# A change to a kernel

A Trainium2 kernel in raw Bass. Each change is traced through the code before it is run; then its result is given, and at the end why.

## The inputs

From the reference program:

~~~python
D_MODEL = 1024
BATCH = 1
SEQ = 256
DEPTH = 2
EPS = 1e-6
HG_HEADS = 4
HG_HEAD_DIM = 128
HG_DIM = HG_HEADS * HG_HEAD_DIM
GLA_HEADS = 4
GLA_DK = 64
GLA_DV = 128
GLA_KDIM = GLA_HEADS * GLA_DK
GLA_VDIM = GLA_HEADS * GLA_DV
GLA_RANK = 16
GLA_TAU = 16.0
LA_CHUNK = 64
NSA_HEADS = 8
NSA_KV_GROUPS = 2
NSA_REP = NSA_HEADS // NSA_KV_GROUPS
NSA_DH = 64
NSA_DIM = NSA_HEADS * NSA_DH
NSA_KV_DIM = NSA_KV_GROUPS * NSA_DH
CMP_STRIDE = 16
CMP_BLK = 2 * CMP_STRIDE
CMP_HID = 128
SLC_BLK = 64
N_SEL = 16
WIN = 512
Q_BLOCK = 128
ROPE_THETA = 500000.0
ROT_DIM = NSA_DH // 4
N_BRANCH = 3
FF_DIM = ((8 * D_MODEL // 3 + 255) // 256) * 256
IN_SPLITS = (HG_DIM, HG_DIM, HG_DIM, HG_DIM,
             GLA_KDIM, GLA_KDIM, GLA_VDIM, GLA_RANK, GLA_VDIM,
             NSA_DIM, NSA_KV_DIM, NSA_KV_DIM, NSA_KV_DIM, NSA_KV_DIM, NSA_KV_DIM, NSA_KV_DIM,
             3 * NSA_HEADS,
             N_BRANCH * D_MODEL)
IN_COLS = sum(IN_SPLITS)
CHUNK = 64
N_ODD = DEPTH // 2
def setup_inputs(seed=0):
    out = dict(first_inputs(seed))
    for name, value in second_inputs(seed + 1).items():
        if name != "x":
            out[name + "_2"] = value
    return out
def setup_inputs(seed=0):
    import zlib
    import numpy as np
    out = dict(_drawn_inputs(seed))
    spreads = {}
    factors = {'hg_lb': 2.908,
     'hg_norm_g': 4.204,
     'gla_norm_g': 3.474,
     'cmp_pos_k': 22.271,
     'pool_scale_2': 3.583,
     'rel_bias_2': 4.864,
     'ssm_conv_b_2': 5.849,
     'ssm_D_2': 3.702,
     'ssm_norm_w_2': 3.419,
     'moe_b_group_2': 17.644,
     'moe_b_expert_2': 22.626,
     'cmp_pos_v': 2.886,
     'norm2_g': 3.132}
    for name, (base, spread) in spreads.items():
        noise = np.random.default_rng([zlib.crc32(name.encode()), seed]).standard_normal(out[name].shape)
        drawn = base * np.exp(spread * noise) if base else spread * noise
        out[name] = __import__('jax').numpy.asarray(drawn.astype(out[name].dtype))
    for name, factor in factors.items():
        out[name] = (out[name] * factor).astype(out[name].dtype)
    return out
~~~

## The kernel

This version passes the check below. Parts that the changes do not touch are left out, as marked.

~~~python
from contextlib import ExitStack
import numpy as np
import concourse.bass as bass
from concourse import mybir
ALU = mybir.AluOpType
ACT = mybir.ActivationFunctionType
F32 = mybir.dt.float32
U32 = mybir.dt.uint32
AX_X = mybir.AxisListType.X
P = 128
T = 256
TT = T // P
D = 1024
KD = D // P
# ... lines 15 to 18 left out
BLOCKS = 8
UNIT = BLOCKS * P
RING = 4
BANK = 512
HG_H, HG_D = 4, 128
GLA_H, GLA_DK, GLA_DV, GLA_RANK = 4, 64, 128, 16
GLA_TAU = 16.0
NSA_H, NSA_G, NSA_DH = 8, 2, 64
CMP_STRIDE, CMP_BLK, CMP_HID = 16, 32, 128
NCMP = T // CMP_STRIDE - 1
ROT = NSA_DH // 4
THETA = 500000.0
N_BR = 3
FF = 2816
KF = FF // P
LEVELS = 7
CHUNK = 64
POOL_WINDOWS = (2, 4, 8, 16)
ATT_H, ATT_DH = 8, 64
REL = 256
SSM_IN = 2048
KS = SSM_IN // P
SSM_H, SSM_P, SSM_G, SSM_N, SSM_CONV = 32, 64, 8, 128, 4
KX = (SSM_IN + 2 * SSM_G * SSM_N) // P
E_G, E_PER = 4, 8
E_N = E_G * E_PER
RT = E_G + E_N
def columns(spec):
    at, out = 0, {}
# ... lines 48 to 51 left out
CONST, N_CONST = columns([
# ... lines 53 to 66 left out
IN_AT = {}
# ... lines 68 to 74 left out
UNITS1 = [("hf", 4), ("hq", 4), ("hi", 4), ("hog", 4), ("gq", 2), ("gk", 2), ("gv", 4), ("misc", 1), ("gog", 4),
          ("nkc", 2), ("nvc", 2), ("nks", 2), ("nkw", 2), ("nq", 4), ("nvsw", 2), ("w1k", 2), ("w1v", 2),
# ... lines 77 to 83 stand in the diff
    k, n = w.shape
    return w.reshape(k // P, P, n // P, P).transpose(2, 0, 1, 3).reshape(-1, P, P)
# ... lines 86 to 91 stand in the diff
    return np.broadcast_to(v.reshape(1, -1), (P, v.size))
def pack(spec, total, parts, dtype=np.float32):
    out = np.zeros((P, total), dtype)
    for name, a in parts.items():
        at, n = spec[name]
# ... lines 97 to 100 left out
def stream_hybrid(w_in, w1k, w1v, br_hg, br_gla, br_nsa, w_out, wg, wu, wd):
    def cols(name):
        at, n = IN_AT[name]
        return w_in[:, at:at + n]
    def twice(name):
        w = cols(name).reshape(D, NSA_G, 1, NSA_DH)
        return np.concatenate([w, w], axis=2).reshape(D, 2 * P)
    feature = lambda w: units_of(weight_blocks(w))
    misc = np.zeros((D, P), w_in.dtype)
# ... lines 110 to 112 left out
    mgate, mix = feature(cols("mgate")), []
    for b, w in enumerate((br_hg, br_gla, br_nsa)):
# ... lines 115 to 124 stand in the diff
    for name, n in UNITS1:
# ... lines 126 to 137 stand in the diff
    s_, t_ = i[:, None], i[None, :]
    upper = (s_ <= t_).astype(np.float32)
    ones = np.ones((P, P), np.float32)
    zeros = np.zeros((P, P), np.float32)
    rot = np.zeros((P, P), np.float32)
    half = ROT // 2
    for base in (0, NSA_DH):
# ... lines 145 to 152 left out
    for base in (0, NSA_DH):
# ... lines 154 to 158 left out
    count = np.stack([w / np.minimum(np.arange(16) + 1, w) for w in POOL_WINDOWS]).astype(np.float32)
# ... lines 160 to 175 left out
        self.sem, self.n, self.base = sem, 0, 0
# ... lines 177 to 181 left out
        self.eng, self.count = eng, count
# ... lines 183 to 187 left out
        self.dram, self.raw, self.high, self.low, self.raw_full = dram, raw, high, low, raw_full
        self.unit_done, self.high_done, self.split = unit_done, high_done, split
        self.place, self.loads, self.base, self.limit = 0, [0] * RING, 0, None
    def load(self, sp, index, slot):
        src = self.dram[index, :, :] if isinstance(index, int) else \
            self.dram[bass.ds(index, 1), :, :].rearrange("o p n -> p (o n)")
        sp.dma_start(self.raw[:, slot, :], src).then_inc(self.raw_full[slot], 16)
    def round_high(self, act, slot):
        return act.copy(self.high[:, slot, :], self.raw[:, slot, :])
    def take_low(self, dve, slot):
        return dve.tensor_tensor(self.low[:, slot, :], self.raw[:, slot, :], self.high[:, slot, :].bitcast(F32),
                                 ALU.subtract)
    def claim(self, n):
        return Units(self, n)
class Units:
    def __init__(self, ring, n):
        self.ring, self.first, self.n = ring, ring.place, n
        self.done0, self.split0, self.high0 = ring.unit_done.n, ring.split.n, ring.high_done.n
# ... lines 206 to 210 left out
        self.more = [ring.limit is None or self.first + i + RING < ring.limit for i in range(n)]
# ... lines 212 to 214 left out
        ring.split.n += n
        ring.high_done.n += n
# ... lines 217 to 224 stand in the diff
            s = (self.first + i) % RING
            act.wait_ge(*self.done(i))
            act.wait_ge(self.ring.raw_full[s], 16 * self.turn[i])
            self.ring.round_high(act, s).then_inc(self.ring.high_done.sem, 1)
    def vector(self, dve, i):
        if self.more[i]:
            dve.wait_ge(self.ring.high_done.sem, self.high0 + i + 1)
            self.ring.take_low(dve, (self.first + i) % RING).then_inc(self.ring.split.sem, 1)
    def sync(self, sp, which=None):
        for i in range(self.n) if which is None else which:
            if self.load_more[i]:
                sp.wait_ge(self.ring.split.sem, self.split0 + i + 1)
                self.ring.load(sp, self.ring.base + (self.first + i + 2 * RING), (self.first + i) % RING)
def three_products(pe, out, stationary, moving, start, stop, **more):
    (sh, sl), (mh, ml) = stationary, moving
    pe.matmul(out, sh, mh, start=start, stop=False, **more)
    pe.matmul(out, sl, mh, start=False, stop=False, **more)
    return pe.matmul(out, sh, ml, start=False, stop=stop, **more)
class Product:
    def __init__(self, units, block0, tiles, kt, banks, token_major=False):
        self.units, self.block0, self.kt, self.banks, self.token_major = units, block0, kt, banks, token_major
# ... lines 246 to 255 left out
    def units_of(self, j):
        lo = self.block0 + 2 * j * self.kt
        hi = lo + self.pairs[j][3] * self.kt
        return range(lo // BLOCKS, hi // BLOCKS)
# ... lines 260 to 268 left out
    def tensor(self, pe, x, j):
        b, before, done, tiles = self.pairs[j]
        if before:
            pe.wait_ge(self.banks.read[b], before)
        blk = self.block0 + 2 * j * self.kt
# ... lines 274 to 288 stand in the diff
                    high, low = self.units.arrived(pe, blk // BLOCKS)
                at = blk % BLOCKS * P
                ins = three_products(pe, self.banks.ps[:, b, m * T:(m + 1) * T], (high[:, at:at + P], low[:, at:at + P]),
                                     (xh[:, k, :], xl[:, k, :]), k == 0, k == self.kt - 1)
                if blk % BLOCKS == BLOCKS - 1:
                    ins.then_inc(self.units.ring.unit_done.sem, 1)
                elif m == tiles - 1 and k == self.kt - 1:
                    ins.then_inc(self.banks.done.sem, 1)
# ... lines 297 to 299 left out
        self.ps, self.read, self.done, self.n = ps, read, done, n
# ... lines 301 to 306 left out
def hybrid_and_moe(nc, stream, const_in, par1_in, lb_in, par2_in, ada_in, c_in, bias_in, x_in, out):
    with ExitStack() as everywhere:
# ... lines 309 to 314 left out
        def sb(name, shape, scope=everywhere, dt=F32):
            return scope.enter_context(nc.sbuf_tensor(name, shape, dt))
        ps = everywhere.enter_context(nc.psum_tensor("ps", [P, 8, BANK], F32))
        raw = sb("raw", [P, RING, UNIT])
        high = sb("high", [P, RING, UNIT], dt=F32R)
        low = sb("low", [P, RING, UNIT], dt=F32R)
        const = sb("const", [P, N_CONST])
        par1 = sb("par1", [P, N_PAR1])
# ... lines 323 to 328 left out
        sq = sb("sq", [P, KD, T])
        stat = sb("stat", [P, 4, T])
        small = sb("small", [P, 2, 8])
# ... lines 332 to 340 left out
        ident, ones = C("ident"), C("ones")
        ring = Ring(stream, raw, high, low, [sem(f"raw_full{i}") for i in range(RING)], signal("unit_done"),
                    signal("high_done"), signal("unit_split"))
        banks = Banks(ps, [sem(f"bank_read{i}") for i in range(4)], signal("bank_done"), 4)
# ... lines 345 to 347 left out
        dve_step, act_step, pool_step = signal("dve_step"), signal("act_step"), signal("pool_step")
        squares, summed, variance, deviation = (signal(n) for n in ("squares", "summed", "variance", "deviation"))
        to_pe, to_pe2, to_act, to_act2, to_dve, to_dve2, to_pool = (
            signal(n) for n in ("for_tensor", "for_tensor2", "for_scalar", "for_scalar2", "for_vector",
                                "for_vector2", "for_gpsimd"))
# ... lines 353 to 358 left out
        def tell(ins, count):
            return ins.then_inc(count.sem, count.one())
# ... lines 361 to 376 left out
                def _(sp):
                    for s in range(RING):
                        sp.wait_ge(ring.raw_full[s], 16 * (ring.loads[s] + 1))
            with new_block() as block:
                @block.sync
                def _(sp):
                    for s in range(RING):
                        sp.sem_clear(ring.raw_full[s])
            with new_block() as block:
                @block.sync
                def _(sp):
                    for s in range(RING):
                        sp.sem_inc(ring.raw_full[s], 16)
                    sp.sem_inc(ring.high_done.sem, RING)
                    sp.sem_inc(ring.split.sem, RING)
# ... lines 392 to 411 left out
            def _(dve):
                for s in range(RING):
                    dve.wait_ge(ring.high_done.sem, s + 1)
                    ring.take_low(dve, s).then_inc(ring.split.sem, 1)
        ring.loads = [1] * RING
        ring.high_done.n = ring.split.n = RING
# ... lines 418 to 459 left out
        def residual_product(n_units, kt, x, gate=None, mods=None):
# ... lines 461 to 467 left out
                def _(sp):
                    for i in range(n_units):
                        if mods is not None:
                            mods.sync(sp, IN_SWIGLU + i)
                        w.sync(sp, [i])
                @block.tensor
                def _(pe):
                    for j in range(KD // 2):
                        prod.tensor(pe, x, j)
                @block.scalar
                def _(act):
                    for i in range(n_units):
                        w.scalar(act, i)
# ... lines 481 to 506 left out
        branches = ExitStack()
        hf = sb("hf", [P, HG_H, T], branches)
        hq = sb("hq", [P, HG_H, T], branches)
        hk = sb("hk", [P, HG_H, T], branches)
        hv = sb("hv", [P, TT, 512], branches)
        hog = sb("hog", [P, 4, T], branches)
        gq = sb("gq", [P, 2, T], branches)
        gk = sb("gk", [P, 2, T], branches)
# ... lines 515 to 521 stand in the diff
        vc = sb("vc", [P, 2, T], branches)
        vsw = sb("vsw", [P, TT, 2 * P], branches)
        yh = sb("yh", [P, 3, 4, T], branches, F32R)
        yl = sb("yl", [P, 3, 4, T], branches, F32R)
        W = sb("W", [P, 3, 4 * T], branches)
        scores = sb("scores", [P, 8, P], branches)
        cross = sb("cross", [P, 4, P], branches)
        with new_block() as block:
            @block.sync
            def _(sp):
                sp.dma_start(lb[:, :], lb_in).then_inc(loaded, 16)
                sp.wait_ge(loaded, 16 * 4)
# ... lines 534 to 549 left out
            def _(act):
                act.wait_ge(to_act.sem, to_act.base + 1)
                act.activation(lbw[:, 3, :], lbw[:, 1, :], ACT.Exp)
                tell(act.activation(lbw[:, 4, :], lbw[:, 2, :], ACT.Exp), to_dve)
                act.wait_ge(to_act.sem, to_act.base + 2)
                tell(act.activation(lbw[:, 0, :], lbw[:, 5, :], ACT.Ln), to_dve)
        class Projections:
            def __init__(self):
# ... lines 558 to 564 stand in the diff
            def take(self, n):
                self.mine = range(self.mine.stop, self.mine.stop + n)
                return self.mine
            def units(self, p):
# ... lines 569 to 572 left out
            def tensor(self, pe, p):
                _, prod, j = self.pairs[p]
                prod.tensor(pe, h, j)
            def scalar(self, act, p):
# ... lines 577 to 580 left out
                if name in ("hq", "hog", "gog"):
                    dst = {"hq": hq, "hog": hog, "gog": gog}[name]
                    acc = prod.wait(act, j)
                    act.activation(dst[:, 2 * j:2 * j + 2, :], acc.rearrange("p (m t) -> p m t", m=2), ACT.Silu) \
                        .then_inc(prod.read(j), 1)
                self.w.scalar(act, units[-1])
            def vector(self, dve, p):
                name, prod, j = self.pairs[p]
                units = self.units(p)
                for i in units[:-1]:
                    self.w.vector(dve, i)
                if name not in ("hq", "hog", "gog"):
# ... lines 593 to 600 stand in the diff
                        dst = {"hi": hv, "gv": gv, "nvsw": vsw}[name]
                        ins = dve.tensor_copy(dst[:, :, j * 2 * P:(j + 1) * 2 * P], acc3)
# ... lines 603 to 606 left out
                    ins.then_inc(prod.read(j), 1)
# ... lines 608 to 612 left out
                def _(sp):
                    proj.sync(sp)
                @block.tensor
                def _(pe):
                    for p in mine:
                        proj.tensor(pe, p)
                @block.scalar
                def _(act):
                    for p in mine:
                        proj.scalar(act, p)
                @block.vector
                def _(dve):
                    for p in mine:
                        proj.vector(dve, p)
# ... lines 627 to 635 left out
        def prepare_hgrn(layer, proj, n):
# ... lines 637 to 639 left out
            with new_block() as block:
                @block.sync
                def _(sp):
                    proj.sync(sp)
                @block.tensor
                def _(pe):
                    for p in mine:
                        proj.tensor(pe, p)
# ... lines 648 to 670 left out
                def _(act):
                    log_sigmoid_tail(act, dist, (to_act.sem, to_act.base + 1), to_dve)
                    proj.scalar(act, mine[0])
                    act.wait_ge(to_act.sem, to_act.base + 2)
                    act.activation(flat(hk[:, :, :]), flat(hk[:, :, :]), ACT.Exp)
                    log_sigmoid_tail(act, dist, (to_act.sem, to_act.base + 3), to_dve)
                    for p in mine[1:]:
                        proj.scalar(act, p)
        def prepare_gla(proj, n):
            mine = proj.take(n)
            with new_block() as block:
                @block.sync
                def _(sp):
                    proj.sync(sp)
# ... lines 685 to 695 stand in the diff
                    tell(ins, to_dve)
                @block.vector
# ... lines 698 to 704 stand in the diff
                    for m in range(2):
# ... lines 706 to 714 left out
                def _(act):
                    for p in mine:
                        proj.scalar(act, p)
                    log_sigmoid_tail(act, W[:, 2, 0:2 * T], (to_act.sem, to_act.base + 1), to_dve2)
# ... lines 719 to 737 left out
                def _(sp):
                    proj.sync(sp)
# ... lines 740 to 747 left out
                    def halves(a, lv):
                        m = 1 << lv
                        v4 = a.rearrange("p (n two m) -> p n two m", two=2, m=m)
                        return v4[:, :, 0, :], v4[:, :, 1, :]
# ... lines 752 to 875 left out
        def attention(block, items, q_of, k_of, add_of, weight_of, small, prob, turned, values, act_after,
# ... lines 877 to 932 left out
            def _(act):
                def exponentials(i):
                    s = small[:, i % 2, :]
                    act.wait_ge(to_act.sem, to_act.base + i + 1)
# ... lines 937 to 948 left out
        cstat = sb("cstat", [P, 4, 16], branches)
# ... lines 950 to 957 stand in the diff
                def _(pe):
                    for j in range(5):
                        if j == 4:
                            pe.wait_ge(to_pe.sem, to_pe.base + 1)
# ... lines 962 to 964 left out
                def _(dve):
                    done = InOrder(dve, dve_step)
                    cos, sin = (C(n).unsqueeze(1).broadcast_to([P, 2, T]) for n in ("cos", "sin"))
                    for j in range(5):
# ... lines 969 to 973 left out
                        if j == 0:
                            tell(ins, to_pe)
# ... lines 976 to 986 stand in the diff
                    w.sync(sp)
# ... lines 988 to 1008 stand in the diff
                    for i in range(4):
                        dve.tensor_copy(vcm[32 * i:32 * i + NCMP, :], ps[32 * i:32 * i + NCMP, 7, 0:NSA_G * NSA_DH])
                @block.tensor
                def _(pe):
# ... lines 1013 to 1032 stand in the diff
                        for g in range(NSA_G):
                            ins = pe.matmul(ps[32 * i:32 * i + NCMP, 7, g * NSA_DH:(g + 1) * NSA_DH],
                                            hid[:, 1, g * NCMP:(g + 1) * NCMP], P1("w2_v"), start=True, stop=True,
                                            tile_position=(0, 32 * i))
# ... lines 1037 to 1055 stand in the diff
            lo = h % 2 * NSA_DH
            return buf[lo:lo + NSA_DH, h // 2, t * P:(t + 1) * P]
# ... lines 1058 to 1106 left out
                def _(act):
                    act.wait_ge(to_act.sem, to_act.base + 1)
                    tell(act.activation(W[:, 1, 0:BANK], W[:, 1, 0:BANK], ACT.Exp, scale=NSA_DH ** -0.5), to_dve)
# ... lines 1110 to 1157 left out
                def _(sp):
                    w.sync(sp)
# ... lines 1160 to 1197 left out
                def _(act):
                    for c in range(KD // 2):
                        tell(act.copy(hh[:, 2 * c:2 * c + 2, :], x[:, 2 * c:2 * c + 2, :]), to_dve)
                @block.vector
                def _(dve):
                    for c in range(KD // 2):
                        low_half(dve, c, x)
# ... lines 1205 to 1207 left out
        ADA = 6 * KD
# ... lines 1209 to 1250 left out
                def _(sp):
                    for i in range(w.n):
                        mods.sync(sp, min(i // 4 * 3 + min(i % 4, 2), IN_SWIGLU))
                        w.sync(sp, [i])
                @block.tensor
                def _(pe):
                    for j in range(KF):
                        prod.tensor(pe, h, j)
# ... lines 1259 to 1289 left out
                def _(sp):
                    w.sync(sp)
# ... lines 1292 to 1298 left out
                def _(act):
                    for i in range(w.n):
                        w.scalar(act, i)
                @block.vector
                def _(dve):
                    for i in range(w.n):
                        w.vector(dve, i)
# ... lines 1306 to 1311 left out
                def _(act):
                    act.dma_start(par1[:, :], par1_in[bass.ds(layer, 1), :, :].rearrange("o p n -> p (o n)")) \
                        .then_inc(par_loaded, 16)
                    act.wait_ge(par_loaded, 16)
# ... lines 1316 to 1343 left out
        ring.place, ring.base, ring.limit = 0, DEPTH * N_U1, N_U2
# ... lines 1345 to 1372 left out
            bias = sb("bias", [P, ATT_H, 3 * P], pa)
# ... lines 1374 to 1379 left out
                def _(sp):
                    w.sync(sp)
                @block.tensor
                def _(pe):
                    for prod in prods:
                        for j in range(2):
                            prod.tensor(pe, h, j)
# ... lines 1387 to 1422 left out
                        done(dve.tensor_tensor(mean[:, 0, d, 0:16], win[:, 0:16], C("count", 16 * d, 16), ALU.mult))
# ... lines 1424 to 1435 left out
                def _(act):
                    for d in range(4):
                        act.wait_ge(to_act.sem, to_act.base + d + 1)
                        tell(act.copy(cath[:, d, :], mean[:, 0, d, :]), to_dve)
# ... lines 1440 to 1539 left out
        hidden_done, silu_done, column_ready, product_step, weighed, hidden_high = (
            signal(n) for n in ("hidden_done", "silu_done", "combine_columns_ready", "silu_times_up",
                                "hidden_weighed", "hidden_high"))
# ... lines 1543 to 1556 stand in the diff
                return not isinstance(i, int) or first + i * per + k + ahead * RING < ring.limit
            with new_block() as block:
                @block.sync
                def _(sp):
                    def turn(i):
# ... lines 1562 to 1582 stand in the diff
                                pe.wait_ge(column_ready.sem, i + (col0 + 2))
                            for t in range(TT):
# ... lines 1585 to 1676 stand in the diff
            inner = mb.enter_context(ExitStack())
# ... lines 1678 to 1692 left out
                def _(sp):
                    w.sync(sp)
                @block.tensor
                def _(pe):
                    for j in range(24):
                        prod.tensor(pe, h, j)
# ... lines 1699 to 1751 left out
                def _(act):
                    log_sigmoid_tail(act, soft[:, :], (to_act.sem, to_act.base + 1), to_dve2)
                    tell(act.activation(acs[:, 0, :], P2("a_log"), ACT.Exp), to_dve2)
# ... lines 1755 to 1863 left out
                def _(act):
                    for h in range(SSM_H):
                        act.wait_ge(seg_ready.sem, seg_ready.base + h + 1)
                        tell(act.activation(seg[:, h % 4, :], seg[:, h % 4, :], ACT.Exp), exp_done)
# ... lines 1868 to 1904 left out
                def _(act):
                    for c in range(4):
                        tell(act.copy(zh[:, 4 * c:4 * c + 4, :], z[:, 4 * c:4 * c + 4, :]), to_dve)
# ... lines 1908 to 1929 left out
            def _(sp):
                sp.dma_start(out, xT[:, :, :]).then_inc(stored, 16)
                sp.wait_ge(stored, 16)
def kernel(x, norm1_g, w_in, hg_lb, hg_norm_g, gla_w2, gla_b, gla_norm_g, cmp_pos_k, cmp_pos_v,
# ... lines 1934 to 1940 left out
    A = np.asarray
    fc = lambda v: feature_columns(A(v))
    units = []
    for l in range(DEPTH):
        units += stream_hybrid(*(A(w[l]) for w in (w_in, cmp_w1_k, cmp_w1_v, w_br_hg, w_br_gla, w_br_nsa, w_out,
                                                   w_ffn_gate, w_ffn_up, w_ffn_down)))
# ... lines 1947 to 1953 stand in the diff
    def pos(v):
        return A(v).reshape(-1, 2, NSA_DH).transpose(1, 2, 0).reshape(P, -1)
    par1 = np.stack([pack(PAR1, N_PAR1, {
# ... lines 1957 to 1987 left out
~~~

## The check

Each version is built for the chip and then run in the instruction-level simulator with its race detector on. The run must end, and the outputs must be finite and agree with the reference within bounds. A version can fail by a data race, a semaphore race, a deadlock, NaN or inf, wrong values, a read of memory that it has not written, or a refusal by the build. The simulator fills memory that was never written with NaN and refuses most reads of bytes that still belong to an earlier tile.

## Change 1, to the kernel above

~~~diff
--- before.py
+++ after.py
@@ -77,7 +77,7 @@
           ("mix", 36), ("w_out", 8), ("ffn_gu", 44), ("ffn_d", 22), ("filler", 3)]
 N_U1 = sum(n for _, n in UNITS1)
 assert N_U1 % RING == 0
-UNITS2 = [("mix_in", 16), ("mix_out", 8), ("moe0", 96), ("ssm_in", 48), ("ssm_out", 16), ("moe1", 96)]
+UNITS2 = [("mix_in", 16), ("mix_out", 8), ("moe0", 97), ("ssm_in", 48), ("ssm_out", 16), ("moe1", 97)]
 N_U2 = sum(n for _, n in UNITS2)
 N_UNITS = DEPTH * N_U1 + N_U2
 def weight_blocks(w):
@@ -86,6 +86,9 @@
 def units_of(blocks):
     n = len(blocks) // BLOCKS
     return blocks.reshape(n, BLOCKS, P, P).transpose(0, 2, 1, 3).reshape(n, P, UNIT)
+def token_major_units(w):
+    k, n = w.shape
+    return w.reshape(-1, 4, P, n // (2 * P), 2 * P).transpose(3, 0, 2, 1, 4).reshape(-1, P, UNIT)
 def feature_columns(v):
     return v.reshape(-1, P).T
 def rows(v):
@@ -115,10 +118,11 @@
         branch = feature(w)
         for j in range(KD // 2):
             mix += [mgate[8 * b + 2 * j:8 * b + 2 * j + 2], branch[j:j + 1]]
-    parts = {n: feature(cols(n)) for n in ("hf", "hq", "hi", "gq", "gk", "gv", "nq", "hog", "gog")}
+    parts = {n: feature(cols(n)) for n in ("hf", "hq", "gq", "gk", "nq", "hog", "gog")}
     parts.update({n: feature(twice(n)) for n in ("nkc", "nvc", "nks", "nkw")})
     parts.update({
-        "misc": feature(misc), "nvsw": feature(np.concatenate([cols("nvs"), cols("nvw")], axis=1)),
+        "hi": token_major_units(cols("hi")), "gv": token_major_units(cols("gv")),
+        "misc": feature(misc), "nvsw": token_major_units(np.concatenate([cols("nvs"), cols("nvw")], axis=1)),
         "w1k": units_of(w1k.reshape(-1, P, CMP_HID)), "w1v": units_of(w1v.reshape(-1, P, CMP_HID)),
         "mix": np.concatenate(mix), "w_out": feature(w_out), "ffn_gu": feature(gu), "ffn_d": feature(wd),
         "filler": np.zeros((3, P, UNIT), w_in.dtype)})
@@ -126,12 +130,11 @@
         assert len(parts[name]) == n, (name, len(parts[name]))
     return [parts[name] for name, n in UNITS1]
 def moe_units(w1, w3, w2):
-    out = []
-    for e in range(0, E_N, 2):
-        for i in (e, e + 1):
-            out += [units_of(weight_blocks(w1[i])), units_of(weight_blocks(w3[i]))]
-        out += [w2[e:e + 2]]
-    return np.concatenate(out)
+    before, out = np.zeros((1, P, UNIT), w2.dtype), []
+    for e in range(E_N):
+        out += [units_of(weight_blocks(w1[e])), units_of(weight_blocks(w3[e])), before]
+        before = w2[e:e + 1]
+    return np.concatenate(out + [before])
 def constants():
     i = np.arange(P)
     t = np.arange(T)
@@ -217,8 +220,10 @@
     def done(self, i):
         return self.ring.unit_done.sem, self.done0 + i + 1
     def arrived(self, pe, i):
+        pe.wait_ge(self.ring.split.sem, self.split0 - RING + i + 1)
+        return self.halves(i)
+    def halves(self, i):
         s = (self.first + i) % RING
-        pe.wait_ge(self.ring.split.sem, self.split0 - RING + i + 1)
         return self.ring.high[:, s, :], self.ring.low[:, s, :]
     def scalar(self, act, i):
         if self.more[i]:
@@ -274,15 +279,16 @@
         xh, xl = x
         for m in range(tiles):
             if self.token_major:
-                high, low = self.units.arrived(pe, blk // BLOCKS)
-                for t in range(TT):
-                    for k in range(self.kt):
-                        w = (a[:, k * P:(k + 1) * P] for a in (high, low))
-                        ins = three_products(pe, self.banks.ps[:, b, t * T + m * P:t * T + (m + 1) * P],
-                                             (xh[:, k, t * P:(t + 1) * P], xl[:, k, t * P:(t + 1) * P]), tuple(w),
-                                             k == 0, k == self.kt - 1)
-                ins.then_inc(self.units.ring.unit_done.sem, 1)
-                blk += self.kt
+                for k in range(self.kt):
+                    i = blk // BLOCKS + k // 4
+                    if m == 0 and k % 4 == 0:
+                        self.units.arrived(pe, i)
+                    at = k % 4 * 2 * P
+                    ins = three_products(pe, self.banks.ps[:, b, m * T:(m + 1) * T],
+                                         (xh[:, k, m * P:(m + 1) * P], xl[:, k, m * P:(m + 1) * P]),
+                                         [a[:, at:at + 2 * P] for a in self.units.halves(i)], k == 0, k == self.kt - 1)
+                    if m == 1 and k % 4 == 3:
+                        ins.then_inc(self.units.ring.unit_done.sem, 1)
                 continue
             for k in range(self.kt):
                 if blk % BLOCKS == 0 or (m == 0 and k == 0):
@@ -515,7 +521,6 @@
         gg = sb("gg", [P, 2, T], branches)
         gv = sb("gv", [P, TT, 512], branches)
         glr = sb("glr", [P, T], branches)
-        gl_tok = sb("gl_tok", [P, TT, GLA_RANK], branches)
         gates = sb("gates", [P, TT, 24], branches)
         gog = sb("gog", [P, 4, T], branches)
         qk = sb("qk", [P, 10, T], branches)
@@ -558,7 +563,7 @@
                 self.w = ring.claim(sum(n for _, n in UNITS1[:15]))
                 self.pairs, at = [], 0
                 for name, n in UNITS1[:15]:
-                    prod = Product(self.w, at * BLOCKS, n, KD, banks, name in ("hi", "misc", "gv", "nvsw"))
+                    prod = Product(self.w, at * BLOCKS, n, KD, banks, name in ("hi", "gv", "nvsw"))
                     self.pairs += [(name, prod, j) for j in range((n + 1) // 2)]
                     at += n
                 self.mine = range(0)
@@ -593,8 +598,8 @@
                     acc = prod.wait(dve, j)
                     acc3 = acc.rearrange("p (m t) -> p m t", m=2)
                     if name == "misc":
-                        dve.tensor_copy(gl_tok[:, :, :], acc3[:, :, 0:GLA_RANK])
-                        ins = dve.tensor_copy(gates[:, :, :], acc3[:, :, 32:32 + 24])
+                        dve.tensor_copy(glr[0:GLA_RANK, :], acc[0:GLA_RANK, 0:T])
+                        ins = dve.tensor_copy(glr[32:32 + 24, :], acc[32:32 + 24, 0:T])
                     elif name == "gq":
                         ins = dve.tensor_scalar(gq[:, :, :], acc3, GLA_DK ** -0.5, None, ALU.mult)
                     elif name in ("hi", "gv", "nvsw"):
@@ -685,11 +690,11 @@
                 @block.tensor
                 def _(pe):
                     for t in range(TT):
-                        ins = pe.transpose(ps[0:GLA_RANK, 4, t * P:(t + 1) * P], gl_tok[:, t, :], ident)
+                        ins = pe.transpose(ps[:, 4, t * 32:t * 32 + 24], glr[32:32 + 24, t * P:(t + 1) * P],
+                                           ident[32:32 + 24, 32:32 + 24])
                     tell(ins, to_dve)
                     for p in mine:
                         proj.tensor(pe, p)
-                    pe.wait_ge(to_pe.sem, to_pe.base + 1)
                     for m in range(2):
                         ins = pe.matmul(ps[:, 5, m * T:(m + 1) * T], P1("gla_w2")[0:GLA_RANK, m * P:(m + 1) * P],
                                         glr[0:GLA_RANK, :], start=True, stop=True)
@@ -698,7 +703,7 @@
                 def _(dve):
                     done = InOrder(dve, dve_step)
                     dve.wait_ge(to_dve.sem, to_dve.base + 1)
-                    tell(dve.tensor_copy(glr[0:GLA_RANK, :], ps[0:GLA_RANK, 4, 0:T]), to_pe)
+                    dve.tensor_copy(gates[:, :, :], ps[:, 4, 0:2 * 32].rearrange("p (t n) -> p t n", t=TT)[:, :, 0:24])
                     for p in mine:
                         proj.vector(dve, p)
                     dve.wait_ge(to_dve.sem, to_dve.base + 2)
@@ -950,8 +955,7 @@
         kcd = sb("kcd", [P, 2 * NCMP], branches)
         vcm = sb("vcm", [P, NSA_G * NSA_DH], branches)
         hid = sb("hid", [P, 2, 2 * NCMP], branches)
-        posh = sb("posh", [P, 32], branches, F32R)
-        posl = sb("posl", [P, 32], branches, F32R)
+        both = sb("window_halves", [P, 2, 16, 2 * (2 * NCMP + 2)], branches, F32R)
         def rope():
             with new_block() as block:
                 @block.tensor
@@ -976,11 +980,9 @@
                         done(dve.tensor_tensor(x, x, cos, ALU.mult))
                         done(dve.tensor_tensor(x, x, turned, ALU.add))
         def compress(w):
-            kd = [W[:, 0, i * 2 * T:(i + 1) * 2 * T].rearrange("p (g t) -> p g t", g=2) for i in range(2)]
-            kh, kl = ([a[:, 2, 2 * i:2 * i + 2, :] for i in range(2)] for a in (yh, yl))
+            cols = 2 * NCMP + 2
+            win = [W[:, i, 0:16 * cols].rearrange("p (j c) -> p j c", c=cols) for i in range(2)]
             at, _ = PAR1["pos_k"]
-            pos = par1[:, at:at + 32]
-            rows_ = ((slice(0, NSA_DH), T), (slice(NSA_DH, P), T - 1))
             with new_block() as block:
                 @block.sync
                 def _(sp):
@@ -988,21 +990,28 @@
                 @block.vector
                 def _(dve):
                     for i, src in enumerate((qk[:, 4:6, :], vc[:, :, :])):
-                        dve.tensor_copy(kd[i][0:NSA_DH, :, :], src[0:NSA_DH, :, :])
-                        ins = dve.tensor_copy(kd[i][NSA_DH:P, :, 0:T - 1], src[NSA_DH:P, :, 1:T])
-                        tell(ins, to_act)
+                        for half in range(2):
+                            r = slice(half * NSA_DH, (half + 1) * NSA_DH)
+                            for g in range(NSA_G):
+                                first = src[r, g, 0:T].rearrange("p (n j two) -> p two j n", j=8, two=2)[:, half, :, :]
+                                c = slice(g * NCMP, (g + 1) * NCMP)
+                                dve.tensor_copy(win[i][r, 0:8, c], first[:, :, 0:NCMP])
+                                dve.tensor_copy(win[i][r, 8:16, c], first[:, :, 1:NCMP + 1])
+                        pos = par1[:, at + 16 * i:at + 16 * (i + 1)]
+                        tell(dve.tensor_copy(win[i][:, :, 2 * NCMP:cols], pos.unsqueeze(2).broadcast_to([P, 16, 2])),
+                             to_act)
                     for i in range(2):
                         dve.wait_ge(to_dve.sem, to_dve.base + i + 1)
-                        if i == 0:
-                            dve.tensor_tensor(posl[:, :], pos, posh[:, :].bitcast(F32), ALU.subtract)
-                        for r, n in rows_:
-                            ins = dve.tensor_tensor(kl[i][r, :, 0:n], kd[i][r, :, 0:n], kh[i][r, :, 0:n].bitcast(F32),
-                                                    ALU.subtract)
-                        tell(ins, to_pe)
+                        tell(dve.tensor_tensor(both[:, i, :, cols:2 * cols], win[i],
+                                               both[:, i, :, 0:cols].bitcast(F32), ALU.subtract), to_pe)
                     for i in range(2):
                         w.vector(dve, 2 * i)
                         dve.wait_ge(*w.done(2 * i + 1))
-                        tell(dve.tensor_copy(cstat[:, 0, i:i + 1], ps[:, 4 + i, 64:65]), to_act)
+                        done = InOrder(dve, dve_step)
+                        s = W[:, 2, 64 * i:64 * i + cols]
+                        done(dve.tensor_copy(s, ps[:, 4 + i, cols:2 * cols]))
+                        done(dve.tensor_tensor(s, s, ps[:, 4 + i, 0:cols], ALU.add))
+                        tell(dve.tensor_copy(cstat[:, 0, i:i + 1], s[:, cols - 1:cols]), to_act)
                         w.vector(dve, 2 * i + 1)
                     dve.wait_ge(to_dve.sem, to_dve.base + 3)
                     dve.tensor_copy(kcd[:, :], ps[:, 6, 0:2 * NCMP])
@@ -1013,20 +1022,15 @@
                     for i in range(2):
                         pe.wait_ge(to_pe.sem, to_pe.base + i + 1)
                         halves = [w.arrived(pe, 2 * i + u) for u in range(2)]
-                        for what in range(2):
-                            for j in range(2 * BLOCKS):
-                                if what:
-                                    x = [a[:, 16 * i + j:16 * i + j + 1].broadcast_to([P, 2]) for a in (posh, posl)]
-                                    o = ps[:, 4 + i, 64:66]
-                                else:
-                                    x = [a[i][:, :, 2 * j:2 * j + CMP_STRIDE * (NCMP - 1) + 1:CMP_STRIDE]
-                                         .rearrange("p g n -> p n g") for a in (kh, kl)]
-                                    o = ps[:, 4 + i, 0:2 * NCMP].rearrange("p (n g) -> p n g", g=2)
-                                at = j % BLOCKS * P
-                                ins = three_products(pe, o, [a[:, at:at + P] for a in halves[j // BLOCKS]], x, j == 0,
-                                                     j == 2 * BLOCKS - 1)
-                                if what and j % BLOCKS == BLOCKS - 1:
-                                    ins.then_inc(ring.unit_done.sem, 1)
+                        for j in range(2 * BLOCKS):
+                            at = j % BLOCKS * P
+                            wh, wl = (a[:, at:at + P] for a in halves[j // BLOCKS])
+                            pe.matmul(ps[:, 4 + i, 0:2 * cols], wh, both[:, i, j, :], start=(j == 0), stop=False,
+                                      skip_group_check=True)
+                            ins = pe.matmul(ps[:, 4 + i, 0:cols], wl, both[:, i, j, 0:cols], start=False,
+                                            stop=(j == 2 * BLOCKS - 1), skip_group_check=True)
+                            if j % BLOCKS == BLOCKS - 1:
+                                ins.then_inc(ring.unit_done.sem, 1)
                     pe.wait_ge(to_pe2.sem, to_pe2.base + 2)
                     pe.matmul(ps[:, 6, 0:2 * NCMP], P1("w2_k"), hid[:, 0, :], start=True, stop=True)
                     for i in range(4):
@@ -1037,19 +1041,14 @@
                     tell(ins, to_dve)
                 @block.scalar
                 def _(act):
-                    act.copy(posh[:, :], pos)
                     for i in range(2):
                         act.wait_ge(to_act.sem, to_act.base + i + 1)
-                        for r, n in rows_:
-                            ins = act.copy(kh[i][r, :, 0:n], kd[i][r, :, 0:n])
-                        tell(ins, to_dve)
+                        tell(act.copy(both[:, i, :, 0:cols], win[i]), to_dve)
                     for i in range(2):
                         w.scalar(act, 2 * i)
                         act.wait_ge(to_act.sem, to_act.base + i + 3)
-                        ins = act.activation(hid[:, i, :].rearrange("p (g n) -> p g n", g=2),
-                                             ps[:, 4 + i, 0:2 * NCMP].rearrange("p (n g) -> p g n", g=2), ACT.Gelu_apprx_tanh,
-                                             bias=cstat[:, 0, i:i + 1])
-                        tell(ins, to_pe2)
+                        tell(act.activation(hid[:, i, :], W[:, 2, 64 * i:64 * i + 2 * NCMP], ACT.Gelu_apprx_tanh,
+                                            bias=cstat[:, 0, i:i + 1]), to_pe2)
                         w.scalar(act, 2 * i + 1)
                     act.activation(flat(gates[:, :, :]), flat(gates[:, :, :]), ACT.Sigmoid)
         def query_half(h, buf, t):
@@ -1543,14 +1542,12 @@
         hidh = sb("hidden_high_half", [P, 2, T], adaln, F32R)
         hidl = sb("hidden_low_half", [P, 2, T], adaln, F32R)
         def experts(l, last):
-            assert ring.place % RING == 0
             turns, per, per_slot = E_N // 4, 12, 12 // RING
             first, loads = ring.place, list(ring.loads)
             unit0, high0, split0 = ring.unit_done.n, ring.high_done.n, ring.split.n
             hid0, silu0, col0, prod0 = hidden_done.n, silu_done.n, column_ready.n, product_step.n
             weighed0, hhigh0 = weighed.n, hidden_high.n
-            up_unit = [6 * (j // 2) + 2 * (j % 2) for j in range(4)]
-            down_unit = [6 * (j // 2) + 4 + j % 2 for j in range(4)]
+            slot = lambda k: (first + k) % RING
             hidden = [sq[:, j, :] for j in range(2)]
             looped = turns - 1 if last else turns
             def more(i, k, ahead):
@@ -1562,21 +1559,33 @@
                         for k in range(per):
                             if more(i, k, 2):
                                 sp.wait_ge(ring.split.sem, i * per + (split0 + k + 1))
-                                ring.load(sp, i * per + (ring.base + first + k + 2 * RING), k % RING)
+                                ring.load(sp, i * per + (ring.base + first + k + 2 * RING), slot(k))
                     with sp.Fori(0, looped) as i:
                         turn(i)
                     if last:
                         turn(looped)
+                    else:
+                        sp.wait_ge(ring.split.sem, split0 + turns * per + 1)
+                        ring.load(sp, ring.base + first + turns * per + 2 * RING, slot(0))
                 @block.tensor
                 def _(pe):
                     pe.wait_ge(column_ready.sem, col0 + 1)
                     for b in range(4):
                         pe.matmul(ps[:, 4 + b, :], ones, flat(sq[:, 4:6, :]), start=True, stop=True,
                                   skip_group_check=True)
+                    def halves(i, k):
+                        pe.wait_ge(ring.split.sem, i * per + (split0 - RING + k + 1))
+                        return high[:, slot(k), :], low[:, slot(k), :]
+                    def down(i, j):
+                        pe.wait_ge(hidden_done.sem, i * 4 + (hid0 + 1 + j + 1))
+                        w = halves(i, 3 * j + 2 if j < 4 else per)
+                        for m in range(KD):
+                            ins = three_products(pe, ps[:, 4 + m // 2, m % 2 * T:(m % 2 + 1) * T],
+                                                 [a[:, m * P:(m + 1) * P] for a in w],
+                                                 (hidh[:, (j + 1) % 2, :], hidl[:, (j + 1) % 2, :]), False, False,
+                                                 skip_group_check=True)
+                        ins.then_inc(ring.unit_done.sem, 1)
                     with pe.Fori(0, turns) as i:
-                        def halves(k):
-                            pe.wait_ge(ring.split.sem, i * per + (split0 - RING + k + 1))
-                            return high[:, k % RING, :], low[:, k % RING, :]
                         def up(j):
                             pe.wait_ge(hidden_done.sem, i * 4 + (hid0 + j + 1))
                             if j == 0:
@@ -1585,92 +1594,86 @@
                                 pe.matmul(ps[:, 2 + j % 2, t * P:(t + 1) * P],
                                           ccol[:, t, j:j + 1].broadcast_to([P, P]), ident, start=True, stop=True)
                             for m in range(2):
-                                w = halves(up_unit[j] + m)
+                                w = halves(i, 3 * j + m)
                                 for k in range(KD):
                                     ins = three_products(pe, ps[:, j % 2, m * T:(m + 1) * T],
                                                          [a[:, k * P:(k + 1) * P] for a in w], (hh[:, k, :], hl[:, k, :]),
                                                          k == 0, k == KD - 1)
                                 ins.then_inc(ring.unit_done.sem, 1)
-                        def down(j):
-                            w = halves(down_unit[j])
-                            pe.wait_ge(hidden_done.sem, i * 4 + (hid0 + 2 + j + 1))
-                            for m in range(KD):
-                                ins = three_products(pe, ps[:, 4 + m // 2, m % 2 * T:(m % 2 + 1) * T],
-                                                     [a[:, m * P:(m + 1) * P] for a in w],
-                                                     (hidh[:, j % 2, :], hidl[:, j % 2, :]), False, False,
-                                                     skip_group_check=True)
-                            ins.then_inc(ring.unit_done.sem, 1)
-                        for j in (0, 2):
+                        for j in range(4):
                             up(j)
-                            up(j + 1)
-                            down(j)
-                            down(j + 1)
-                @block.scalar
-                def _(act):
+                            down(i, j)
+                    down(turns - 1, 4)
+                @block.scalar
+                def _(act):
+                    def next_high(i, k):
+                        if more(i, k, 1):
+                            s = slot(k)
+                            act.wait_ge(ring.unit_done.sem, i * per + (unit0 + k + 1))
+                            act.wait_ge(ring.raw_full[s], i * (16 * per_slot) + 16 * (loads[s] + k // RING + 1))
+                            ring.round_high(act, s).then_inc(ring.high_done.sem, 1)
                     def turn(i):
-                        def next_high(k):
-                            if more(i, k, 1):
-                                s = k % RING
-                                act.wait_ge(ring.unit_done.sem, i * per + (unit0 + k + 1))
-                                act.wait_ge(ring.raw_full[s], i * (16 * per_slot) + 16 * (loads[s] + k // RING + 1))
-                                ring.round_high(act, s).then_inc(ring.high_done.sem, 1)
                         for j in range(4):
-                            k = up_unit[j]
-                            next_high(k)
+                            k = 3 * j
+                            next_high(i, k)
                             act.wait_ge(ring.unit_done.sem, i * per + (unit0 + k + 2))
                             act.wait_ge(hidden_done.sem, i * 4 + (hid0 + j + 1))
                             act.activation(hidden[j % 2], ps[:, j % 2, 0:T], ACT.Silu).then_inc(silu_done.sem, 1)
-                            next_high(k + 1)
+                            next_high(i, k + 1)
                             act.wait_ge(weighed.sem, i * 4 + (weighed0 + j + 1))
-                            act.wait_ge(ring.unit_done.sem, i * per + (unit0 + down_unit[j] - 5))
+                            act.wait_ge(ring.unit_done.sem, i * per + (unit0 + k))
                             act.copy(hidh[:, j % 2, :], hidden[j % 2]).then_inc(hidden_high.sem, 1)
-                            if j % 2:
-                                next_high(down_unit[j] - 1)
-                                next_high(down_unit[j])
+                            next_high(i, k + 2)
                     with act.Fori(0, looped) as i:
                         turn(i)
                     if last:
                         turn(looped)
+                    else:
+                        next_high(turns - 1, per)
                 @block.vector
                 def _(dve):
                     dve.memset(sq[:, 4:6, :], 0.0).then_inc(column_ready.sem, 1)
                     dve.memset(small[:, 0, 0:1], 0.0).then_inc(hidden_done.sem, 1)
-                    dve.memset(small[:, 0, 1:2], 0.0).then_inc(hidden_done.sem, 1)
+                    dve.wait_ge(column_ready.sem, col0 + 1)
+                    for half in (hidh, hidl):
+                        ins = dve.tensor_copy(half[:, 1, :], sq[:, 4, :])
+                    ins.then_inc(hidden_done.sem, 1)
+                    def next_low(i, k):
+                        if more(i, k, 1):
+                            dve.wait_ge(ring.high_done.sem, i * per + (high0 + k + 1))
+                            ring.take_low(dve, slot(k)).then_inc(ring.split.sem, 1)
                     def turn(i):
-                        def next_low(k):
-                            if more(i, k, 1):
-                                dve.wait_ge(ring.high_done.sem, i * per + (high0 + k + 1))
-                                ring.take_low(dve, k % RING).then_inc(ring.split.sem, 1)
                         dve.tensor_copy(ccol[:, :, :], combine[:, :, bass.ds(i * 4, 4)]).then_inc(column_ready.sem, 1)
                         for j in range(4):
-                            next_low(up_unit[j])
+                            next_low(i, 3 * j)
                             dve.wait_ge(silu_done.sem, i * 4 + (silu0 + j + 1))
                             dve.tensor_tensor(hidden[j % 2], hidden[j % 2], ps[:, j % 2, T:2 * T], ALU.mult) \
                                 .then_inc(product_step.sem, 1)
                             dve.wait_ge(product_step.sem, i * 4 + (prod0 + j + 1))
                             dve.tensor_tensor(hidden[j % 2], hidden[j % 2], ps[:, 2 + j % 2, 0:T], ALU.mult) \
                                 .then_inc(weighed.sem, 1)
-                            next_low(up_unit[j] + 1)
+                            next_low(i, 3 * j + 1)
                             dve.wait_ge(hidden_high.sem, i * 4 + (hhigh0 + j + 1))
                             dve.tensor_tensor(hidl[:, j % 2, :], hidden[j % 2], hidh[:, j % 2, :].bitcast(F32),
                                               ALU.subtract).then_inc(hidden_done.sem, 1)
-                            if j % 2:
-                                next_low(down_unit[j] - 1)
-                                next_low(down_unit[j])
+                            next_low(i, 3 * j + 2)
                     with dve.Fori(0, looped) as i:
                         turn(i)
                     if last:
                         turn(looped)
-                    dve.wait_ge(ring.unit_done.sem, unit0 + turns * per)
+                    else:
+                        next_low(turns - 1, per)
+                    dve.wait_ge(ring.unit_done.sem, unit0 + turns * per + 1)
                     for m in range(KD):
                         dve.scalar_tensor_tensor(xT[:, m, :], ps[:, 4 + m // 2, m % 2 * T:(m % 2 + 1) * T],
                                                  gate(l, 1)[:, m:m + 1], xT[:, m, :], ALU.mult, ALU.add)
-            for count, n in ((ring.unit_done, turns * per), (ring.split, turns * per), (ring.high_done, turns * per),
+            for count, n in ((ring.unit_done, turns * per + 1), (ring.split, turns * per + 1),
+                             (ring.high_done, turns * per + 1),
                              (hidden_done, 2 + E_N), (silu_done, E_N), (column_ready, 1 + turns),
                              (product_step, E_N), (weighed, E_N), (hidden_high, E_N)):
                 count.n += n
-            ring.place += turns * per
-            ring.loads = [n + turns * per_slot for n in loads]
+            ring.place += turns * per + 1
+            ring.loads = [n + turns * per_slot + (s == slot(0)) for s, n in enumerate(loads)]
         def mamba():
             mb = ExitStack()
             z = sb("z", [P, KS, T], mb)
@@ -1947,7 +1950,7 @@
     feature = lambda w: units_of(weight_blocks(A(w)))
     mix = A(mix_w_in_2[0])
     ssm = A(ssm_w_in_2[0])
-    units += [feature(mix), feature(mix_w_out_2[0]), moe_units(A(moe_w1_2[0]), A(moe_w3_2[0]), A(moe_w2_2[0])),
+    units += [feature(mix[:, :1536]), token_major_units(mix[:, 1536:]), feature(mix_w_out_2[0]), moe_units(A(moe_w1_2[0]), A(moe_w3_2[0]), A(moe_w2_2[0])),
               feature(ssm[:, :SSM_IN + KX * P]), feature(ssm_w_out_2[0]),
               moe_units(A(moe_w1_2[1]), A(moe_w3_2[1]), A(moe_w2_2[1]))]
     stream = np.concatenate(units)
~~~

### Trace

1. Inventory, in diff order.
- `UNITS2`: both moe entries go from 96 to 97.
- `token_major_units` is new, applied to hi, gv, nvsw and the last 512 mix columns.
- `moe_units`: order per expert becomes w1, w3, previous w2.
- `Units`: `arrived` is split into wait plus `halves`.
- `Product.tensor`: token-major output is now 256 columns wide.
- `gl_tok` is removed; misc becomes feature-major into `glr`.
- `prepare_gla`: two transposes into bank 4, `gates` copied there, the `to_pe` handshake removed.
- `compress`: windows in `W[:, 0:2]`, new `both`, sums in `W[:, 2]`, banks 4 and 5.
- `experts`: rotating slots, down one expert late, a 97th unit.
- `kernel`: stream parts.

2. Stream counts. Does the array match `N_U2`? 16+8+97+48+16+97 = 282. The concatenation gives 12 (1536 columns) + 4 (512 columns) + 8 + 97 + 48 + 16 + 97 = 282. `moe_units` emits 3·32 + 1 = 97. Equal. Layer one keeps its counts.

3. Weight layout. `reshape(-1, 4, P, n // (2 * P), 2 * P).transpose(3, 0, 2, 1, 4)` gives units ordered (256-column block, half of K), each holding four [128, 256] pieces. The reader takes unit `blk // BLOCKS + k // 4` at `k % 4 * 2 * P`. For k=5 that is unit 1, columns 256:512, so K rows 640:768. Correct. Pair j starts at unit 2j, matching the block-major order.

4. Token-major PSUM. Output is `m*T:(m+1)*T`, tokens of tile m by 256 features. The old address `t*T + m*P` covers the same bytes, so `acc3` into `dst[:, :, j*2P:...]` still fits. The `start` of m=1 clears the bank's bits after group m=0 has ended, and its data stays. Width 512 fp32 is one bank.

5. Could freeing units later deadlock? At m=0, `arrived` waits for both units; unit 0 is released at m=1,k=3 and unit 1 at m=1,k=7. Pair p needs slots vacated by pair p-2's units, whose highs and lows are processed before pair p is needed. Ring depth 4 against two held units leaves no cycle. `self.units.halves` at m=1 reads halves already waited for, and they are not replaced until `unit_done`.

6. Mix: the product list lies in omitted lines, so that its token-major member is the last four units cannot be read here. The sizes fit 4 products of 4 units.

7. misc. With n=1, one tile: eight blocks, `blk % BLOCKS == BLOCKS - 1` increments `unit_done` once, as the old branch did. `acc[0:16, 0:T]` and `acc[32:56, 0:T]` start on quadrant boundaries. The old `acc3[:, :, 0:GLA_RANK]` needed acc to be the full 512 columns, so 0:T exists. The misc column fill is omitted, but the old read used the same offsets 0 and 32.

8. `prepare_gla` transposes. Input `glr[32:56, 128 tokens]` and identity `[32:56, 32:56]` share start partition 32 and K=24; output is [128, 24]. Both use one row tile and one bank. Does DVE read early? `tell(ins, to_dve)` is on the second transpose, and the Trainium skill's TensorE page has matmuls complete in program order. DVE then copies bank 4 while PE moves to banks 0-3 and 5. Columns 24:32 are never read, since the slice is `[:, :, 0:24]`.

9. Removed wait `to_pe.base + 1`: it ordered the DVE write of `glr` before the bank 5 matmul. `glr[0:16]` is now written when misc is evacuated. Was that an earlier block? The old transpose read `gl_tok`, filled by that same evacuation, before any product of this block, so yes. `gates` is read by the Sigmoid in `compress`, later.

10. Windows. Token = 16n + 2j + half from `"p (n j two) -> p two j n"`. Slices 0:15 give offset pairs 0-7; slices 1:16 give pairs 8-15. Columns are g·15+n; `hid` is also (g n). Last case n=14, j=15, half=1: 224+31 = 255, in range. Position columns 30:32 are filled by broadcast. All 16·32 = 512 columns of `win[i]` are written before `tell(..., to_act)`.

11. Halves. ACT waits 1 and 2, writes `both[..., 0:32]`; DVE waits `to_dve` 1 and 2, writes 32:64, signals `to_pe`. PE waits that, which follows ACT's write transitively. Matmul one covers columns 0:64 with start only at j=0; matmul two adds wl·xh to 0:32 with start False. Bits for 0:64 are set by the first matmul, so later ones accumulate. Columns 32:64 hold wh·xl. Adding the parts gives the same three products as before.

12. Is `s` safe? DVE waits `w.done(2i+1)`, incremented by the final matmul of j=15. The copy and sum each go through `done`, the sum has one PSUM input, and `cstat` takes `s[:, 31:32]`. The ACT wait i+3 counts the two window tells plus the `cstat` tells up to this one. `W[:, 2, 64i:...]` is disjoint for the two i. Nothing in this block otherwise uses `W[:, 2]`. Whether `W[:, 1]` and `W[:, 2]` hold live data at the call depends on omitted call order; the old code already overwrote `W[:, 0]`, and later code reuses `W[:, 1]` as scratch. The closure's `at` is not rebound in the vector function.

13. Space: `both` is 2·16·64·4 = 8192 bytes, less 256 and 128 removed. The constant and parameter widths are omitted, so no total can be formed.

14. Experts, slots. moe0 starts at place 24, moe1 at 24+97+64 = 185, slot 1. Twelve units per turn are three per slot, so `slot(k)` is constant over turns. `raw_full` for k=96: 7·48 + 16·(loads+3+1) = 16·(loads+25); that is slot(0)'s 25th unit. `loads` adds 24, plus 1 for slot(0). The following `Units` claims use `(first + i) % RING`, and layer one already claims from place 43.

15. PE waits for expert n=4i+j. Initial `hidden_done` is 2. `up` waits n+1 (experts to n-2 finished, banks free); `down` waits n+2 (expert n-1 finished) and reads `hidh[:, (j+1)%2]`, its parity. For n=0 it waits 2: both halves' row 1 were zeroed, and unit 2 is zeros. For the tail, 28+6 = 34 = 2+32.

16. Overwrites. ACT writes `hidh[n%2]` after `unit_done` ≥ 3n; down of expert n-2 is unit 3n-1, so it has finished. DVE's `hidl` follows `hidden_high`. Silu into `hidden` waits n+1. `ccol` at a new turn is rewritten after the silu of j=3, which waited on matmuls issued after the column matmuls.

17. Cycle? up(n) needs units 3n and 3n+1, made after 3n-4 and 3n-3 are done: ACT handles those in expert n-2 and at the start of n-1. down's unit 3n+2 replaces 3n-2, handled in n-1 before its hidden write. ACT's last `unit_done` wait of n-1, 3n, needs only down of n-2, which PE issues before up(n). No cycle.

18. Last turn of moe1: highs need 185+84+k+4 < 282, k ≤ 8, total 84+9 = 93 splits. The final down waits for `split0` - 4 + 97 = +93. Loads: k ≤ 4, last unit 281. For moe0, the `else` arms supply the 97th load, high and low. DVE's final wait is `unit0` + 97, matching 97 increments.

19. Weighing: no fault was found. The riskiest new access is the delayed `down` reading `hidh`/`hidl`, closed by `pe.wait_ge(hidden_done.sem, i * 4 + (hid0 + 1 + j + 1))` and, for reuse, ACT's wait on `unit0 + k`. What remains is the unseen space total, W's liveness and the mix product order. The forecast is a pass.

Verdict before the run: it passes the check (chance of passing: 84 in 100).

### Result

The version passed the check.

## Why change 1 passed

A near version failed with a data race:

~~~text
RaceCondition: Single-core race (core 0)
READ(sq) without proper synchronization with prior op WRITE(sq) which is DVE instruction #1551, but this READ is only synchronized with DVE instructions through #1550.
Prior Instruction I-11161 : DVE Memset out=[dt.float32@sq_set+1024:[[2048, 128], [1, 512]]] mode=Const constant=0  update:S[combine_columns_ready]++1
Current Instruction I-11163 : DVE TensorCopy out=[dt.float32r@hidden_high_half_set+256:[[512, 128], [1, 256]]] in=[dt.float32@sq_set+1024:[[2048, 128], [1, 256]]] 
~~~

From that version to this one:

~~~diff
--- before.py
+++ after.py
@@ -1635,4 +1635,5 @@
                     dve.memset(sq[:, 4:6, :], 0.0).then_inc(column_ready.sem, 1)
                     dve.memset(small[:, 0, 0:1], 0.0).then_inc(hidden_done.sem, 1)
+                    dve.wait_ge(column_ready.sem, col0 + 1)
                     for half in (hidh, hidl):
                         ins = dve.tensor_copy(half[:, 1, :], sq[:, 4, :])
~~~

The easiest place to break is the start of `experts` on Vector. `dve.memset(sq[:, 4:6, :], 0.0)` writes the zeros, and `dve.tensor_copy(half[:, 1, :], sq[:, 4, :])` reads them to seed the delayed first `down`. Both are on one engine. The line between them, `dve.wait_ge(column_ready.sem, col0 + 1)`, waits for the memset's own increment, the only one that this call of `experts` has made on that semaphore by then.

The near version lacks only that line. Its message names the pair: I-11161, the Memset that updates `combine_columns_ready`, and I-11163, the TensorCopy into `hidden_high_half`, ordered only through #1550. The memset of `small` stands between them but makes no wait.

The deciding rule is in the message: a same-engine read needs synchronization with the earlier write. The Trainium skill's VectorE page also says the DRAIN does not make such a read safe, yet its measurements found that one intervening Vector operation removed the stale read. Harm on a chip in the near version is therefore unclear, not run.

Later reads are closed too: `down` waits `hid0 + 1 + j + 1`, which for the first expert is `hid0 + 2` and includes the second copy's increment.

The trace in hindsight. The forecast was right. The central checks are steps 15 to 18: the `down` after up(n) waits for n+2 (expert n-1 finished), the tail for 34 = 2 + 32, and the last split needed is +93 = 84 + 9.

The gap is in step 15: "both halves' row 1 were zeroed" is true, but the source `sq[:, 4, :]` and the added `column_ready` wait were never examined, and step 19 named another access as the riskiest.

Steps 6, 7, 9, 12 and 13 rest partly on left-out lines: mix product order, misc columns, the block that evacuates misc, life of `W`, space total. The pass settles these for the check only.

To carry over. When a change adds a Vector read of bytes that a recent Vector instruction wrote, look between them for a wait that covers the writer, such as one on its own increment or that of a later Vector compute instruction, or for an explicit drain; queue order, even with another instruction in between, did not satisfy the race detector.
